# Start-up of the projection: mean square, token normalisation, high/low split of the first weight chunk and of the gate columns redistributed over Vector, Scalar and Pool

A Trainium2 kernel in raw Bass, reviewed for correctness before it was run.

## The reference

~~~python
import jax
import jax.numpy as jnp
from jax import lax
import numpy as np
D_MODEL = 1024
BATCH = 1
SEQ = 256
DEPTH = 1
ATTN_HEADS = 8
ATTN_HEAD_DIM = 64
ATTN_WIDTH = ATTN_HEADS * ATTN_HEAD_DIM
MOBA_BLOCK = 256
MOBA_TOP_K = 3
Q_BLOCK = 128
MLSTM_HEADS = 4
MLSTM_HEAD_DIM = 128
MLSTM_WIDTH = MLSTM_HEADS * MLSTM_HEAD_DIM
MLSTM_CHUNK = 128
CONV_WIDTH = 4
FFN_HIDDEN = -(-8 * D_MODEL // (3 * 256)) * 256
NORM_EPS = 1e-6
IN_SPLITS = (ATTN_WIDTH, ATTN_WIDTH, ATTN_WIDTH,
             MLSTM_WIDTH, MLSTM_WIDTH, MLSTM_WIDTH, MLSTM_WIDTH,
             MLSTM_HEADS, MLSTM_HEADS, D_MODEL, D_MODEL)
IN_WIDTH = sum(IN_SPLITS)
kernel_name = 'hybrid_moba_mlstm_swiglu'
def rms_norm(x, g):
    xf = x.astype(jnp.float32)
    y = xf * lax.rsqrt(jnp.mean(xf * xf, axis=-1, keepdims=True) + NORM_EPS)
    return (y * g.astype(jnp.float32)).astype(x.dtype)
def to_heads(t, n_heads):
    b, s, w = t.shape
    return t.reshape(b, s, n_heads, w // n_heads).transpose(0, 2, 1, 3)
def from_heads(t):
    b, h, s, d = t.shape
    return t.transpose(0, 2, 1, 3).reshape(b, s, h * d)
def causal_depthwise_conv(x, w):
    width = w.shape[0]
    s = x.shape[1]
    xp = jnp.pad(x, ((0, 0), (width - 1, 0), (0, 0)))
    y = xp[:, 0:s] * w[0]
    for j in range(1, width):
        y = y + xp[:, j:j + s] * w[j]
    return y
def moba_attention(q, k, v, slopes):
    b, h, s, d = q.shape
    n_blk = -(-s // MOBA_BLOCK)
    s_pad = n_blk * MOBA_BLOCK
    pad = ((0, 0), (0, 0), (0, s_pad - s), (0, 0))
    k_pad = jnp.pad(k, pad)
    v_pad = jnp.pad(v, pad)
    k_blk = k_pad.reshape(b, h, n_blk, MOBA_BLOCK, d)
    v_blk = v_pad.reshape(b, h, n_blk, MOBA_BLOCK, d)
    k_mean = jnp.mean(k_blk.astype(jnp.float32), axis=3)
    top_k = min(MOBA_TOP_K, n_blk)
    n_sel = top_k * MOBA_BLOCK
    n_q = s // Q_BLOCK
    q_chunks = jnp.moveaxis(q.reshape(b, h, n_q, Q_BLOCK, d), 2, 0)
    b_ix = jnp.arange(b)[:, None, None, None]
    h_ix = jnp.arange(h)[None, :, None, None]
    blk_ids = jnp.arange(n_blk)
    key_off = jnp.arange(MOBA_BLOCK)
    scale = d ** -0.5
    slope = slopes[None, :, None, None]
    def one_block(args):
        q_i, q_blk = args
        t = q_blk * Q_BLOCK + jnp.arange(Q_BLOCK)
        own = (q_blk * Q_BLOCK) // MOBA_BLOCK
        qf = q_i.astype(jnp.float32)
        gate = jnp.einsum('bhqd,bhnd->bhqn', qf, k_mean)
        gate = jnp.where(blk_ids < own, gate, -jnp.inf)
        _, idx = lax.top_k(gate, top_k)
        k_sel = k_blk[b_ix, h_ix, idx].reshape(b, h, Q_BLOCK, n_sel, d)
        v_sel = v_blk[b_ix, h_ix, idx].reshape(b, h, Q_BLOCK, n_sel, d)
        pos_sel = (idx[..., None] * MOBA_BLOCK + key_off).reshape(b, h, Q_BLOCK, n_sel)
        valid_sel = jnp.repeat(jnp.arange(top_k) < own, MOBA_BLOCK)
        s_sel = jnp.einsum('bhqd,bhqkd->bhqk', qf, k_sel.astype(jnp.float32)) * scale
        s_sel = s_sel - slope * (t[:, None] - pos_sel)
        s_sel = jnp.where(valid_sel, s_sel, -jnp.inf)
        k_own = lax.dynamic_slice_in_dim(k_pad, own * MOBA_BLOCK, MOBA_BLOCK, axis=2)
        v_own = lax.dynamic_slice_in_dim(v_pad, own * MOBA_BLOCK, MOBA_BLOCK, axis=2)
        pos_own = own * MOBA_BLOCK + key_off
        s_own = jnp.einsum('bhqd,bhkd->bhqk', qf, k_own.astype(jnp.float32)) * scale
        s_own = s_own - slope * (t[:, None] - pos_own[None, :])
        s_own = jnp.where(pos_own[None, :] <= t[:, None], s_own, -jnp.inf)
        p = jax.nn.softmax(jnp.concatenate([s_sel, s_own], axis=-1), axis=-1)
        o = (jnp.einsum('bhqk,bhqkd->bhqd', p[..., :n_sel], v_sel.astype(jnp.float32))
             + jnp.einsum('bhqk,bhkd->bhqd', p[..., n_sel:], v_own.astype(jnp.float32)))
        return o.astype(q.dtype)
    out = lax.map(one_block, (q_chunks, jnp.arange(n_q)))
    return jnp.moveaxis(out, 0, 2).reshape(b, h, s, d)
def mlstm_chunkwise(q, k, v, log_i, log_f):
    b, h, s, d = q.shape
    L = MLSTM_CHUNK
    nc = s // L
    def chunks(t):
        return jnp.moveaxis(t.reshape((b, h, nc, L) + t.shape[3:]), 2, 0)
    qf = q.astype(jnp.float32)
    kf = k.astype(jnp.float32) * (d ** -0.5)
    vf = v.astype(jnp.float32)
    bcum = jnp.moveaxis(jnp.cumsum(log_f.reshape(b, h, nc, L), axis=-1), 2, 0)
    causal = jnp.tril(jnp.ones((L, L), dtype=bool))
    def step(carry, xs):
        C, n, m = carry
        qc, kc, vc, ic, bc = xs
        dmat = bc[..., :, None] - bc[..., None, :] + ic[..., None, :]
        dmat = jnp.where(causal, dmat, -jnp.inf)
        inter = bc + m[..., None]
        m_t = jnp.maximum(inter, jnp.max(dmat, axis=-1))
        w_intra = jnp.exp(dmat - m_t[..., None])
        w_inter = jnp.exp(inter - m_t)
        sc = jnp.einsum('bhtd,bhsd->bhts', qc, kc) * w_intra
        num = (w_inter[..., None] * jnp.einsum('bhtd,bhde->bhte', qc, C)
               + jnp.einsum('bhts,bhse->bhte', sc, vc))
        den = w_inter * jnp.einsum('bhtd,bhd->bht', qc, n) + jnp.sum(sc, axis=-1)
        h_out = num / jnp.maximum(jnp.abs(den), jnp.exp(-m_t))[..., None]
        b_last = bc[..., -1]
        g = b_last[..., None] - bc + ic
        m_new = jnp.maximum(b_last + m, jnp.max(g, axis=-1))
        w_s = jnp.exp(g - m_new[..., None])
        decay = jnp.exp(b_last + m - m_new)
        C = decay[..., None, None] * C + jnp.einsum('bhs,bhsd,bhse->bhde', w_s, kc, vc)
        n = decay[..., None] * n + jnp.einsum('bhs,bhsd->bhd', w_s, kc)
        return (C, n, m_new), h_out
    init = (jnp.zeros((b, h, d, d), jnp.float32),
            jnp.zeros((b, h, d), jnp.float32),
            jnp.zeros((b, h), jnp.float32))
    _, hs = lax.scan(step, init, (chunks(qf), chunks(kf), chunks(vf), chunks(log_i), bcum))
    return jnp.moveaxis(hs, 0, 2).reshape(b, h, s, d)
def head_layer_norm(h, g):
    mu = jnp.mean(h, axis=-1, keepdims=True)
    var = jnp.mean(jnp.square(h - mu), axis=-1, keepdims=True)
    nh, dh = h.shape[1], h.shape[3]
    return (h - mu) * lax.rsqrt(var + NORM_EPS) * g.astype(jnp.float32).reshape(nh, dh)[None, :, None, :]
def setup_inputs(seed: int = 0) -> dict:
    key = jax.random.key(seed)
    ks = jax.random.split(key, 16)
    f32 = jnp.float32
    nrm = lambda k, shp: jax.random.normal(k, shp, f32)
    return {
        'x': nrm(ks[0], (BATCH, SEQ, D_MODEL)),
        'mix_norm_g': 1.0 + 0.02 * nrm(ks[1], (DEPTH, D_MODEL)),
        'w_in': nrm(ks[2], (DEPTH, D_MODEL, IN_WIDTH)) * D_MODEL ** -0.5,
        'conv_qk': nrm(ks[3], (DEPTH, CONV_WIDTH, 2 * MLSTM_WIDTH)) * CONV_WIDTH ** -0.5,
        'b_igate': 0.1 * nrm(ks[4], (DEPTH, MLSTM_HEADS)),
        'b_fgate': jnp.linspace(3.0, 6.0, MLSTM_HEADS, dtype=f32)[None, :] + 0.1 * nrm(ks[5], (DEPTH, MLSTM_HEADS)),
        'mlstm_norm_g': 1.0 + 0.02 * nrm(ks[6], (DEPTH, MLSTM_WIDTH)),
        'w_out_attn': nrm(ks[7], (DEPTH, ATTN_WIDTH, D_MODEL)) * ATTN_WIDTH ** -0.5,
        'w_out_mlstm': nrm(ks[8], (DEPTH, MLSTM_WIDTH, D_MODEL)) * MLSTM_WIDTH ** -0.5,
        'w_o': nrm(ks[9], (DEPTH, D_MODEL, D_MODEL)) * D_MODEL ** -0.5,
        'ffn_norm_g': 1.0 + 0.02 * nrm(ks[10], (DEPTH, D_MODEL)),
        'w_ffn_gate': nrm(ks[11], (DEPTH, D_MODEL, FFN_HIDDEN)) * D_MODEL ** -0.5,
        'w_ffn_up': nrm(ks[12], (DEPTH, D_MODEL, FFN_HIDDEN)) * D_MODEL ** -0.5,
        'w_ffn_down': nrm(ks[13], (DEPTH, FFN_HIDDEN, D_MODEL)) * FFN_HIDDEN ** -0.5,
        'final_norm_g': 1.0 + 0.02 * nrm(ks[14], (D_MODEL,)),
    }
def reference(x, mix_norm_g, w_in, conv_qk, b_igate, b_fgate, mlstm_norm_g,
              w_out_attn, w_out_mlstm, w_o, ffn_norm_g, w_ffn_gate, w_ffn_up,
              w_ffn_down, final_norm_g):
    f32 = jnp.float32
    slopes = jnp.exp2(-8.0 * jnp.arange(1, ATTN_HEADS + 1, dtype=f32) / ATTN_HEADS)
    split_points = np.cumsum(IN_SPLITS)[:-1].tolist()
    for layer in range(DEPTH):
        h = rms_norm(x, mix_norm_g[layer])
        proj = h @ w_in[layer]
        (q_a, k_a, v_a, q_m, k_m, v_m, o_m, i_m, f_m, g_a, g_m) = jnp.split(proj, split_points, axis=-1)
        y_a = from_heads(moba_attention(to_heads(q_a, ATTN_HEADS), to_heads(k_a, ATTN_HEADS),
                                        to_heads(v_a, ATTN_HEADS), slopes))
        qk_m = jax.nn.silu(causal_depthwise_conv(jnp.concatenate([q_m, k_m], axis=-1), conv_qk[layer]))
        q_m, k_m = jnp.split(qk_m, 2, axis=-1)
        log_i = (i_m.astype(f32) + b_igate[layer].astype(f32)).transpose(0, 2, 1)
        log_f = jax.nn.log_sigmoid(f_m.astype(f32) + b_fgate[layer].astype(f32)).transpose(0, 2, 1)
        h_m = mlstm_chunkwise(to_heads(q_m, MLSTM_HEADS), to_heads(k_m, MLSTM_HEADS),
                              to_heads(v_m, MLSTM_HEADS), log_i, log_f)
        h_m = h_m * jax.nn.sigmoid(to_heads(o_m, MLSTM_HEADS).astype(f32))
        y_m = from_heads(head_layer_norm(h_m, mlstm_norm_g[layer])).astype(x.dtype)
        merged = (jax.nn.sigmoid(g_a) * (y_a @ w_out_attn[layer])
                  + jax.nn.sigmoid(g_m) * (y_m @ w_out_mlstm[layer]))
        x = x + merged @ w_o[layer]
        h = rms_norm(x, ffn_norm_g[layer])
        x = x + (jax.nn.silu(h @ w_ffn_gate[layer]) * (h @ w_ffn_up[layer])) @ w_ffn_down[layer]
    return rms_norm(x, final_norm_g)
_drawn_inputs = setup_inputs
def setup_inputs(seed=0):
    import zlib
    import numpy as np
    out = dict(_drawn_inputs(seed))
    spreads = {}
    factors = {'mix_norm_g': 2.738,
     'b_igate': 64.0,
     'mlstm_norm_g': 5.43,
     'ffn_norm_g': 4.402,
     'final_norm_g': 8.265}
    for name, (base, spread) in spreads.items():
        noise = np.random.default_rng([zlib.crc32(name.encode()), seed]).standard_normal(out[name].shape)
        drawn = base * np.exp(spread * noise) if base else spread * noise
        out[name] = jnp.asarray(drawn.astype(out[name].dtype))
    for name, factor in factors.items():
        out[name] = (out[name] * factor).astype(out[name].dtype)
    return out
~~~

## The kernel before

This version passed the check below.

Parts that the change does not touch are left out, as marked.

~~~python
from contextlib import ExitStack
import concourse.bass as bass
from concourse import mybir
ALU = mybir.AluOpType
ACT = mybir.ActivationFunctionType
F32 = mybir.dt.float32
F32R = mybir.dt.float32r
BF16 = mybir.dt.bfloat16
P = 128
S = 256
T = S // P
D = 1024
KT = D // P
H_A, D_A = 8, 64
H_M, D_M = 4, 128
W_A, W_M = H_A * D_A, H_M * D_M
CONV = 4
F = 2816
EPS = 1e-6
MASKED = -1e30
LOWEST = -3.0e38
Q_A, K_A, V_A = 0, W_A, 2 * W_A
Q_M = 3 * W_A
K_M, V_M, O_M = Q_M + W_M, Q_M + 2 * W_M, Q_M + 3 * W_M
I_M = Q_M + 4 * W_M
G_A = I_M + 2 * H_M
G_M = G_A + D
CH = 2048
RAW = 3
RING = 6
BLOCKS = [Q_M, K_M, Q_A, K_A, V_A, V_M, O_M, G_A, G_A + 512, G_M, G_M + 512]
FEATURE_MAJOR = 4
GATES = 7
NB = len(BLOCKS)
C_OUT = 2 * NB
C_WO = C_OUT + 4
C_FFN = C_WO + 4
FG = F // 256
FIRST = 0
QUARTERS = tuple(slice(D // 4 * n, D // 4 * (n + 1)) for n in range(4))
HALVES = (slice(0, D // 2), slice(D // 2, D))
WARM = 23
AHEAD = 4
def slot_of(c):
    return c % RING
def build(nc, x, mix_norm_g, w_in, conv_qk, b_igate, b_fgate, mlstm_norm_g, w_out_attn,
# ... lines 47 to 56 left out
    with ExitStack() as ctx:
        def sb(name, shape, dt=F32):
            return ctx.enter_context(nc.sbuf_tensor(name, shape, dt))
        def sem(name):
            return ctx.enter_context(nc.semaphore(name))
# ... lines 62 to 122 left out
        pp = ctx.enter_context(nc.psum_tensor("pp", [P, 4, 512], F32))
        pa = ctx.enter_context(nc.psum_tensor("pa", [P, 4, 512], F32))
# ... lines 125 to 137 left out
        vec_loaded = sem("vec_loaded")
        wif_loaded = sem("wif_loaded")
        bif_loaded = sem("bif_loaded")
        gain_ffn_loaded = sem("gain_ffn_loaded")
        gain_fin_loaded = sem("gain_fin_loaded")
        x_reloaded = sem("x_reloaded")
        chunk_loaded = [sem(f"chunk_loaded{s}") for s in range(RAW)]
        hi_ready = sem("hi_ready")
        lo_ready = sem("lo_ready")
        chunk_used = sem("chunk_used")
        ones_set = sem("ones_set")
        pool_step = sem("pool_step")
        ident_set = sem("ident_set")
        wif_zeroed = sem("wif_zeroed")
        sel_set = sem("sel_set")
        sel_r_set = sem("sel_r_set")
        mrow_hi_set = sem("mrow_hi_set")
        mrow_lo_set = sem("mrow_lo_set")
        alibi_set = sem("alibi_set")
        sumsq_done = sem("sumsq_done")
        rstd_done = sem("rstd_done")
        normed = sem("normed")
        squares_warm = sem("squares_warm")
        first_half_loaded = sem("first_half_loaded")
        row_hi = [sem(f"row_hi{k}") for k in range(2)]
        first_half_lo = sem("first_half_lo")
        vec_turned = sem("vec_turned")
        vcol_set = sem("vcol_set")
        turned = sem("turned")
        hT_hi_set = sem("hT_hi_set")
        hT_lo_set = sem("hT_lo_set")
        wif_hi_set = sem("wif_hi_set")
        wif_lo_set = sem("wif_lo_set")
        wif_padded = sem("wif_padded")
        tile0_done = sem("tile0_done")
        proj_free = [sem(f"proj_free{s}") for s in range(2)]
        qk_rest = sem("qk_rest")
        tap3_done = sem("tap3_done")
        conv_step = sem("conv_step")
        silu_done = sem("silu_done")
        gates_done = sem("gates_done")
        gate_rows_set = sem("gate_rows_set")
        log_done = sem("log_done")
# ... lines 181 to 249 left out
        def _(sp):
            def load(c, src):
# ... lines 252 to 255 left out
                if c == 0:
                    sp.dma_start(as_source(w_raw[:, 0, 0:CH // 2], src), src[:, 0:2]).then_inc(first_half_loaded, 16)
                    sp.dma_start(as_source(w_raw[:, 0, CH // 2:CH], src), src[:, 2:4]).then_inc(chunk_loaded[0], 16)
                else:
                    sp.dma_start(as_source(w_raw[:, c % RAW, :], src), src).then_inc(chunk_loaded[c % RAW], 16)
            sp.dma_start(x_t[:, 0], x_d[:, 0]).then_inc(x_loaded[0], 16)
            sp.dma_start(x_t[:, 1], x_d[:, 1]).then_inc(x_loaded[1], 16)
            for c in range(C_FFN + 2):
                load(c, chunk_source(c))
                if c == 1:
# ... lines 266 to 268 left out
                    with nc.allow_non_contiguous_dma(reason="eight gate columns"):
                        sp.dma_start(wif_raw, w_in_k[:, :, I_M:I_M + 2 * H_M]).then_inc(wif_loaded, 16)
                if c == 25:
                    sp.wait_ge(prob_turned, H_A // 2)
# ... lines 273 to 278 left out
            with sp.Fori(0, (FG - 1) // 2) as i:
                for j in range(2):
# ... lines 281 to 284 left out
                    for r, src in enumerate(srcs):
# ... lines 286 to 288 left out
                        sp.dma_start(w_raw[:, slot, :].rearrange("p (k n) -> p k n", n=n), src
                                     ).then_inc(chunk_loaded[slot], 16)
            c = C_FFN + 2 + 3 * (FG - 1)
            load(c, down_k[:, 2 * (FG - 1):2 * FG, :])
            for ready, t, h in ((out00_ready, 0, 0), (out01_ready, 0, 1), (out11_ready, 1, 1)):
                sp.wait_ge(ready, 1)
                sp.dma_start(out_d[:, t, HALVES[h]], rb_t[:, t, HALVES[h]]).then_inc(stored, 16)
            sp.wait_ge(stored, 16 * 4)
        @block.gpsimd
        def _(pool):
            steps = [0]
            def link(ins):
                steps[0] += 1
                ins.then_inc(pool_step, 1)
                pool.wait_ge(pool_step, steps[0])
            def rsqrt(n):
                pool.wait_ge(sumsq_done, 2 * n - 3)
                link(nc.gpsimd.tensor_scalar(meansq[:, n:n + 1], sumsq[:, 2 * n:2 * n + 1], EPS, None, ALU.add))
                pool.wait_ge(sumsq_done, 2 * n - 2)
                link(nc.gpsimd.tensor_tensor(meansq[:, n:n + 1], meansq[:, n:n + 1],
                                             sumsq[:, 2 * n + 1:2 * n + 2], ALU.add))
                nc.gpsimd.tensor_tensor(rstd[:, n:n + 1], meansq[:, n:n + 1], minus_half[:, 0:1],
                                        ALU.pow).then_inc(rstd_done, 1)
            nc.gpsimd.memset(minus_half[:, :], -0.5).then_inc(squares_warm, 1)
            link(nc.gpsimd.memset(ident[:, :], 0.0))
            nc.gpsimd.affine_select(out=ident[:, :], in_=ident[:, :], compare_op=ALU.not_equal, fill=1.0,
                                    base=0, pattern=[[-1, P]], channel_multiplier=1).then_inc(ident_set, 1)
            nc.gpsimd.memset(wif_pad, 0.0).then_inc(wif_zeroed, 1)
            for t in range(T):
                pool.wait_ge(square_act, t + 1)
                pool.wait_ge(square_dve, t + 1)
                link(nc.gpsimd.tensor_tensor(meansq[:, t:t + 1], meansq[:, t:t + 1], sumsq[:, 2 * t:2 * t + 1],
                                             ALU.add))
                nc.gpsimd.tensor_tensor(rstd[:, t:t + 1], meansq[:, t:t + 1], minus_half[:, 0:1],
                                        ALU.pow).then_inc(rstd_done, 1)
            pool.wait_ge(hT_lo_set, 4)
            nc.gpsimd.memset(row_one, 1.0).then_inc(ones_set, 1)
            link(nc.gpsimd.memset(sel, 0.0))
            link(nc.gpsimd.affine_select(out=sel.rearrange("p (h n) -> p h n", h=H_M),
                                    in_=sel.rearrange("p (h n) -> p h n", h=H_M),
                                    compare_op=ALU.not_equal, fill=-1.0, base=0,
                                    pattern=[[-1, H_M], [0, P]], channel_multiplier=1))
            nc.gpsimd.affine_select(out=sel.rearrange("p (h n) -> p h n", h=H_M),
                                    in_=sel.rearrange("p (h n) -> p h n", h=H_M),
                                    compare_op=ALU.not_equal, fill=-1.0, base=-32,
                                    pattern=[[-1, H_M], [0, P]], channel_multiplier=1).then_inc(sel_set, 1)
            link(nc.gpsimd.iota(dist[:, 0:128], pattern=[[1, 128]], base=0, channel_multiplier=-1,
                                allow_small_or_imprecise_dtypes=True))
            link(nc.gpsimd.iota(dist[:, 128:384], pattern=[[1, 256]], base=-128, channel_multiplier=-1,
                                allow_small_or_imprecise_dtypes=True))
            for h in range(H_A):
                slope = 2.0 ** (-8.0 * (h + 1) / H_A)
                ins = nc.gpsimd.tensor_scalar(alibi[:, h, :], dist, slope * D_A ** 0.5, None, ALU.mult)
            link(ins)
            for lo in (0, 256):
                part = alibi[:, :, lo:lo + 128]
                nc.gpsimd.affine_select(out=part, in_=part, compare_op=ALU.is_ge, fill=MASKED, base=0,
                                        pattern=[[0, H_A], [-1, 128]], channel_multiplier=1
                                        ).then_inc(alibi_set, 1)
            pool.wait_ge(w_exp_done, 2 * H_M)
            for lo in (0, 256):
                part = wm[:, :, lo:lo + 128]
                nc.gpsimd.affine_select(out=part, in_=part, compare_op=ALU.is_ge, fill=0.0, base=0,
                                        pattern=[[0, H_M], [1, 128]], channel_multiplier=-1
                                        ).then_inc(w_masked, 1)
            pool.wait_ge(var_set, H_M)
            link(nc.gpsimd.tensor_scalar(lnv[:, :], mv[:, :, 1], EPS, None, ALU.add))
            nc.gpsimd.tensor_tensor(lnr[:, :], lnv[:, :], minus_half[:, :], ALU.pow).then_inc(lnr_set, 1)
            for n in range(2, 4):
                rsqrt(n)
            def out_gain(t, h):
                pool.wait_ge(x3_done[2 * t + h], 1)
                nc.gpsimd.tensor_tensor(rb_t[:, t, HALVES[h]], x_t[:, t, HALVES[h]], gain_fin[:, HALVES[h]], ALU.mult
                                        ).then_inc(gained[2 * t + h], 1)
            def out_rsqrt(t):
                pool.wait_ge(x3_meansq_set[t], 1)
                nc.gpsimd.tensor_tensor(rstd[:, 4 + t:5 + t], meansq[:, 4 + t:5 + t], minus_half[:, 0:1],
                                        ALU.pow).then_inc(rstd_done, 1)
            pool.wait_ge(gain_fin_loaded, 16)
            out_gain(0, 1)
            out_rsqrt(0)
            out_rsqrt(1)
        @block.scalar
        def _(act):
            def split_hi(c):
                act.wait_ge(chunk_loaded[c % RAW], 16 * (c // RAW + 1))
                if c >= RING:
                    act.wait_ge(chunk_used, c - RING + 1)
                nc.scalar.activation(w_hi[:, slot_of(c), :], w_raw[:, c % RAW, :], ACT.Copy).then_inc(hi_ready, 1)
            def square(n, h, wait, value):
                act.wait_ge(wait, value)
# ... lines 380 to 382 left out
                nc.scalar.activation(o_sb[:, half], x_t[:, n % 2, half], ACT.Square, scale=D ** -0.5,
                                     accum_out=sumsq[:, 2 * n + h:2 * n + h + 1]).then_inc(sumsq_done, 1)
            def turn_hi(e, t, banks):
                for b in range(2):
                    act.wait_ge(turned, 2 * e + b + 1)
                    nc.scalar.activation(hT_hi[:, 4 * b:4 * b + 4, t * P:(t + 1) * P],
                                         banks[b].rearrange("p (k n) -> p k n", k=4), ACT.Copy).then_inc(hT_hi_set, 1)
            def tap3(n):
                act.wait_ge(chunk_used, max(n + 1, 2))
# ... lines 392 to 422 left out
            def copy_pT(p):
# ... lines 424 to 428 left out
                for e in range(2):
                    ins = nc.scalar.activation(pT[:, e, :], pa[:, 2 + e, 0:384], ACT.Copy)
                ins.then_inc(pT_set, 1)
            def ya_hi(p):
                act.wait_ge(pv_done, p + 1)
                nc.scalar.activation(yT_hi[:, p, :], pa[:, 0, 0:S], ACT.Copy).then_inc(ya_hi_set, 1)
            def norm_half1(t):
                act.wait_ge(rstd_done, t + 1)
                nc.scalar.activation(rb_t[:, t, HALVES[1]], x_t[:, t, HALVES[1]], ACT.Copy, scale=rstd[:, t:t + 1]
                                     ).then_inc(half1_normed, 1)
            def xT_hi(k):
                act.wait_ge(turned, k + 1)
                nc.scalar.activation(hT_hi[:, k, :], xT[k], ACT.Copy, scale=gcol[:, k:k + 1]).then_inc(hT_hi_set, 1)
            act.dma_start(gain_rows, mix_norm_g.rearrange("a (k p) -> (a k) p", p=P)).then_inc(gain_loaded, 16)
            act.wait_ge(squares_warm, 1)
            nc.scalar.activation(sinv[:, 0:8], minus_half[:, :], ACT.Square)
            act.dma_start(vec_rows[0:4, :], mlstm_norm_g.rearrange("a (h p) -> (a h) p", p=P)).then_inc(vec_loaded, 16)
            act.dma_start(vec_rows[4:36, :], conv_qk.rearrange("a j (f p) -> (a j f) p", p=P)).then_inc(vec_loaded, 16)
            for t in range(T):
                act.wait_ge(x_loaded[t], 16)
                if t:
                    act.wait_ge(square_act, 1)
                nc.scalar.activation(o_sb[:, 0:512], x_t[:, t, HALVES[0]], ACT.Square, scale=D ** -0.5,
                                     accum_out=sumsq[:, 2 * t:2 * t + 1]).then_inc(square_act, 1)
            norm_half1(0)
            act.wait_ge(first_half_loaded, 16)
            nc.scalar.activation(w_hi[:, 0, 0:512], w_raw[:, 0, 0:512], ACT.Copy).then_inc(row_hi[0], 1)
            act.wait_ge(gcol_set, 1)
            for k in range(4):
                xT_hi(k)
            act.wait_ge(chunk_loaded[0], 16)
            nc.scalar.activation(w_hi[:, 0, CH // 2:CH], w_raw[:, 0, CH // 2:CH], ACT.Copy).then_inc(hi_ready, 1)
            norm_half1(1)
            split_hi(1)
            for k in range(4, KT):
                xT_hi(k)
            for c in range(2, AHEAD):
                split_hi(c)
                if c == 2:
                    act.wait_ge(wif_padded, 2)
                    nc.scalar.activation(wif[:, :, 0:36], wif_pad, ACT.Copy).then_inc(wif_hi_set, 1)
                    nc.scalar.activation(wif[:, :, 36:64], wif_pad[:, :, 4:32], ACT.Copy).then_inc(wif_hi_set, 1)
            for c in range(C_OUT):
                if c == 1:
                    act.wait_ge(sel_set, 1)
                    nc.scalar.activation(sel_r, sel, ACT.Copy).then_inc(sel_r_set, 1)
                    nc.scalar.activation(m_rows, sel[:, 0:S], ACT.Copy, scale=0.0).then_inc(sel_r_set, 1)
                if c == 3:
                    act.wait_ge(scans_done, 1)
                    nc.scalar.activation(m_rows[0:H_M, :], row_m, ACT.Copy).then_inc(mrow_hi_set, 1)
                    nc.scalar.activation(row_e, row_e, ACT.Exp, scale=-1.0).then_inc(exp_m_done, 1)
                if c in (4, 5):
# ... lines 481 to 572 left out
            def hidden(i, g):
# ... lines 574 to 576 left out
                if i is not FIRST:
                    act.wait_ge(a_lo_set, i * 2 + (g - 1))
                nc.scalar.activation(two(hid), pa[:, 0:2, S:2 * S], ACT.Copy).then_inc(gate_rest, 1)
                act.wait_ge(chunk_used, i * 6 + (C_FFN + 3 * g + 1))
                nc.scalar.activation(two(up_sum), pa[:, 2:4, S:2 * S], ACT.Copy).then_inc(up_rest, 1)
                act.wait_ge(gate_summed, i * 2 + g)
                nc.scalar.activation(hid[:, g % 2, :], hid[:, g % 2, :], ACT.Silu).then_inc(silu_f_done, 1)
# ... lines 584 to 590 left out
            with act.Fori(1, (FG - 1) // 2) as i:
                for j in range(2):
                    c = C_FFN + 2 + 3 * j
                    for r in range(3):
                        act.wait_ge(chunk_loaded[(c + r) % RAW], i * 32 + 16 * ((c + r) // RAW + 1))
                        act.wait_ge(chunk_used, i * 6 + (c + r - RING + 1))
                        nc.scalar.activation(w_hi[:, slot_of(c + r), :], w_raw[:, (c + r) % RAW, :], ACT.Copy
                                             ).then_inc(hi_ready, 1)
                    hidden(i, j)
            split_hi(C_FFN + 2 + 3 * (FG - 1))
            hidden((FG - 1) // 2, 0)
            def out_square(n, ready, cols):
# ... lines 603 to 605 left out
                nc.scalar.activation(o_sb[:, 0:cols.stop - cols.start], x_t[:, n // 2, cols], ACT.Square, scale=D ** -0.5,
                                     accum_out=sumsq[:, 8 + n:9 + n]).then_inc(x3_squares, 1)
            def out_scale(t, h, ready):
                act.wait_ge(gained[2 * t + h], 1)
                act.wait_ge(rstd_done, 5 + t)
                nc.scalar.activation(rb_t[:, t, HALVES[h]], rb_t[:, t, HALVES[h]], ACT.Copy, scale=rstd[:, 4 + t:5 + t]
                                     ).then_inc(ready, 1)
# ... lines 613 to 619 left out
            act.wait_ge(out10_ready, 1)
            act.dma_start(out_d[:, 1, HALVES[0]], rb_t[:, 1, HALVES[0]]).then_inc(stored, 16)
        @block.vector
        def _(dve):
            steps = [0]
            def link(ins):
                steps[0] += 1
                ins.then_inc(dve_step, 1)
                dve.wait_ge(dve_step, steps[0])
            def split_lo(c):
                dve.wait_ge(hi_ready, c + 1)
                nc.vector.tensor_tensor(w_lo[:, slot_of(c), :], w_raw[:, c % RAW, :],
                                        w_hi[:, slot_of(c), :].bitcast(F32), ALU.subtract).then_inc(lo_ready, 1)
            def turn_lo(e, t, banks):
                for b, bank in enumerate(banks):
# ... lines 635 to 651 left out
            def qk_sum(c):
# ... lines 653 to 655 left out
                nc.vector.tensor_tensor(qk_a[:, ft:ft + 2, :], pp[:, 2 * h:2 * h + 2, 0:S], qk_a[:, ft:ft + 2, :],
                                        ALU.add).then_inc(proj_free[h], 1)
            def score_w(h):
                dve.wait_ge(qk_m_done, h + 1)
                if h == 0:
                    dve.wait_ge(w_masked, 2)
                nc.vector.scalar_tensor_tensor(out=wm[:, h, :], in0=pa[:, h % 2, 0:384], scalar=D_M ** -0.5,
                                               in1=wm[:, h, :], op0=ALU.mult, op1=ALU.mult).then_inc(w_ready, 1)
            def score_max(p):
                dve.wait_ge(alibi_set, 2)
# ... lines 666 to 677 left out
                nc.vector.tensor_scalar(nsmax[:, 4 * p:4 * p + 4], smax[:, 4 * p:4 * p + 4], -D_A ** -0.5, None,
                                        ALU.mult).then_inc(nsmax_set, 1)
            def prob_scale(p):
                dve.wait_ge(exp_done, p + 1)
# ... lines 682 to 716 left out
            def merge(t, n):
# ... lines 718 to 726 left out
                link(nc.vector.tensor_tensor(rb_t[part], (pa, pp)[t][:, 2 * n + 1, :], rb_t[part], ALU.mult))
                nc.vector.tensor_tensor(ra_t[part], ra_t[part], rb_t[part], ALU.add).then_inc(merged, 1)
            def residual(t, n, bank, done, value, ready):
                half = slice(512 * n, 512 * (n + 1))
                dve.wait_ge(done, value)
                nc.vector.tensor_tensor(x_t[:, t, half], bank, x_t[:, t, half], ALU.add).then_inc(ready, 1)
            def norm(n, gain):
                t = n % 2
                dve.wait_ge(rstd_done, n + 1)
                for h in range(2):
                    half = slice(512 * h, 512 * (h + 1))
                    nc.vector.scalar_tensor_tensor(out=rb_t[:, t, half], in0=x_t[:, t, half],
                                                   scalar=rstd[:, n:n + 1], in1=gain[:, half],
                                                   op0=ALU.mult, op1=ALU.mult).then_inc(normed, 1)
            def xT_lo(k):
                dve.wait_ge(hT_hi_set, k + 1)
                nc.vector.scalar_tensor_tensor(out=hT_lo[:, k, :], in0=xT[k], scalar=gcol[:, k:k + 1],
                                               in1=hT_hi[:, k, :].bitcast(F32), op0=ALU.mult, op1=ALU.subtract
                                               ).then_inc(hT_lo_set, 1)
            for t in range(T):
                if t:
                    dve.wait_ge(gain_turned, 1)
                    nc.vector.tensor_copy(gcol[:, :], pa[:, 3, 0:KT]).then_inc(gcol_set, 1)
                    dve.wait_ge(square_dve, 1)
                dve.wait_ge(x_loaded[t], 16)
                nc.vector.tensor_tensor_reduce(
                    out=o_sb[:, 512:1024], in0=x_t[:, t, HALVES[1]], in1=x_t[:, t, HALVES[1]], scale=1.0 / D,
                    scalar=EPS, op0=ALU.mult, op1=ALU.add, accum_out=meansq[:, t:t + 1]).then_inc(square_dve, 1)
            for t in range(T):
                dve.wait_ge(rstd_done, t + 1)
                nc.vector.tensor_scalar(rb_t[:, t, HALVES[0]], x_t[:, t, HALVES[0]], rstd[:, t:t + 1], None,
                                        ALU.mult).then_inc(half0_normed, 1)
            dve.wait_ge(first_half_loaded, 16)
            nc.vector.tensor_copy(w_hi[:, 0, 512:1024], w_raw[:, 0, 512:1024]).then_inc(row_hi[1], 1)
            dve.wait_ge(gcol_set, 1)
            for k in range(4):
                xT_lo(k)
            dve.wait_ge(row_hi[0], 1)
            dve.wait_ge(row_hi[1], 1)
            nc.vector.tensor_tensor(w_lo[:, 0, 0:CH // 2], w_raw[:, 0, 0:CH // 2],
                                    w_hi[:, 0, 0:CH // 2].bitcast(F32), ALU.subtract).then_inc(first_half_lo, 1)
            dve.wait_ge(hi_ready, 1)
            nc.vector.tensor_tensor(w_lo[:, 0, CH // 2:CH], w_raw[:, 0, CH // 2:CH],
                                    w_hi[:, 0, CH // 2:CH].bitcast(F32), ALU.subtract).then_inc(lo_ready, 1)
            for k in range(4, KT):
                xT_lo(k)
            for c in range(1, AHEAD):
                split_lo(c)
                if c == 2:
                    dve.wait_ge(vec_turned, 1)
                    nc.vector.tensor_copy(vcol[:, :], pa[:, 3, 0:36]).then_inc(vcol_set, 1)
                    dve.wait_ge(wif_hi_set, 1)
                    nc.vector.tensor_tensor(wif[:, :, 64:100], wif_pad, wif[:, :, 0:36].bitcast(F32), ALU.subtract
                                            ).then_inc(wif_lo_set, 1)
                if c == 1:
                    dve.wait_ge(wif_loaded, 16)
                    dve.wait_ge(wif_zeroed, 1)
                    nc.vector.tensor_copy(wif_pad[:, :, 0:4], wif_raw[:, :, 0:4]).then_inc(wif_padded, 1)
                    nc.vector.tensor_copy(wif_pad[:, :, 32:36], wif_raw[:, :, 4:8]).then_inc(wif_padded, 1)
            for c in range(C_OUT):
                if c == 1:
                    dve.wait_ge(gates_done, 1)
                    dve.wait_ge(bif_loaded, 32)
                    nc.vector.tensor_scalar(row_i, pa[0:H_M, 2, 0:S], b_if[:, 0:1], None, ALU.add)
                    link(nc.vector.tensor_scalar(row_f, pa[32:32 + H_M, 2, 0:S], b_if[:, 1:2], None, ALU.add))
                    nc.vector.tensor_tensor(row_i, pa[64:64 + H_M, 2, 0:S], row_i, ALU.add)
                    link(nc.vector.tensor_tensor(row_f, pa[96:96 + H_M, 2, 0:S], row_f, ALU.add))
                    nc.vector.scalar_tensor_tensor(out=row_l, in0=row_f, scalar=-1.0, in1=row_f, op0=ALU.mult,
                                                   op1=ALU.min).then_inc(gate_rows_set, 1)
                if c == 2:
                    dve.wait_ge(log_done, 1)
                    dve.wait_ge(ones_set, 1)
                    link(nc.vector.scalar_tensor_tensor(out=row_f, in0=row_f, scalar=0.0, in1=row_l,
                                                        op0=ALU.min, op1=ALU.subtract))
                    link(nc.vector.tensor_tensor_scan(row_b, row_one, row_f, 0.0, ALU.mult, ALU.add))
                    link(nc.vector.tensor_tensor(row_i, row_i, row_b, ALU.subtract))
                    link(nc.vector.tensor_tensor_scan(row_m, row_one, row_i, 0.0, ALU.mult, ALU.max))
                    nc.vector.tensor_tensor(row_e, row_b, row_m, ALU.add).then_inc(scans_done, 1)
                    dve.wait_ge(mrow_hi_set, 1)
                    dve.wait_ge(sel_r_set, 2)
# ... lines 807 to 912 left out
            first = hid[:, 0, :].rearrange("p (t n) -> p t n", t=T)
            nc.vector.tensor_tensor(first, pa[:, 2:4, 256:512], first, ALU.mult).then_inc(prod_done, 1)
            split_lo(C_FFN + 6)
            dve.wait_ge(a_hi_set, 1)
# ... lines 917 to 919 left out
            def hidden(i, g):
                def two(ap):
                    return ap[:, g % 2, :].rearrange("p (f n) -> p f n", f=2)
                dve.wait_ge(gate_rest, i * 2 + g)
                nc.vector.tensor_tensor(two(hid), pa[:, 0:2, 0:S], two(hid), ALU.add).then_inc(gate_summed, 1)
                dve.wait_ge(up_rest, i * 2 + g)
                nc.vector.tensor_tensor(two(up_sum), pa[:, 2:4, 0:S], two(up_sum), ALU.add).then_inc(up_summed, 1)
                dve.wait_ge(silu_f_done, i * 2 + g + 1)
                dve.wait_ge(up_summed, i * 2 + g)
# ... lines 929 to 935 left out
            with dve.Fori(1, (FG - 1) // 2) as i:
                for j in range(2):
                    c = C_FFN + 2 + 3 * j
                    for r in range(3):
                        dve.wait_ge(hi_ready, i * 6 + (c + r + 1))
                        nc.vector.tensor_tensor(w_lo[:, slot_of(c + r), :], w_raw[:, (c + r) % RAW, :],
                                                w_hi[:, slot_of(c + r), :].bitcast(F32), ALU.subtract
# ... lines 943 to 946 left out
            def out_meansq(t, squares, first, rest):
                dve.wait_ge(x3_squares, squares)
                nc.vector.scalar_tensor_tensor(out=meansq[:, 4 + t:5 + t], in0=first, scalar=EPS, in1=rest,
                                               op0=ALU.add, op1=ALU.add).then_inc(x3_meansq_set[t], 1)
            dve.wait_ge(gain_fin_loaded, 16)
            residual(0, 0, pp[:, 0, :], ffn_out_done, 1, x3_done[0])
# ... lines 953 to 961 left out
            dve.wait_ge(ffn_out_done, 5)
            nc.vector.tensor_tensor(x_t[last], pa[:, 0, 0:D // 4], x_t[last], ALU.add).then_inc(x3_done[3], 1)
            dve.wait_ge(x3_done[3], 1)
            dve.wait_ge(x3_squares, 3)
            nc.vector.tensor_tensor_reduce(
                out=o_sb[:, 512:512 + D // 4], in0=x_t[last], in1=x_t[last], scale=1.0 / D, scalar=sumsq[:, 10:11],
                op0=ALU.mult, op1=ALU.add, accum_out=meansq[:, 5:6]).then_inc(x3_rest_square, 1)
            dve.wait_ge(x3_rest_square, 1)
            out_meansq(1, 4, sumsq[:, 11:12], meansq[:, 5:6])
            nc.vector.tensor_tensor(rb_t[:, 1, HALVES[0]], x_t[:, 1, HALVES[0]], gain_fin[:, HALVES[0]], ALU.mult
                                    ).then_inc(gained[2], 1)
            dve.wait_ge(rstd_done, 6)
            nc.vector.scalar_tensor_tensor(out=rb_t[:, 1, HALVES[1]], in0=x_t[:, 1, HALVES[1]], scalar=rstd[:, 5:6],
                                           in1=gain_fin[:, HALVES[1]], op0=ALU.mult, op1=ALU.mult
                                           ).then_inc(out11_ready, 1)
        @block.tensor
        def _(pe):
# ... lines 979 to 1009 left out
            def token_product(o, aT_hi, aT_lo, k, t, w, s, start, stop):
                tok = slice(t * P, (t + 1) * P)
                mm(o, aT_hi[:, k, tok], w_hi[:, s, w], start=start, stop=False)
                mm(o, aT_lo[:, k, tok], w_hi[:, s, w], start=False, stop=False)
                return mm(o, aT_hi[:, k, tok], w_lo[:, s, w], start=False, stop=stop)
            def turn(src, banks, halves):
                for b, bank in enumerate(banks):
                    pe.wait_ge(normed, halves + b + 1)
                    for k in range(4):
                        n = 4 * b + k
                        ins = nc.tensor.transpose(bank[:, k * P:(k + 1) * P], src[:, n * P:(n + 1) * P], ident[:, :])
                    ins.then_inc(turned, 1)
            pe.wait_ge(ident_set, 1)
            for n in range(WARM):
                if n == WARM // 2:
                    pe.wait_ge(gain_loaded, 16)
                    nc.tensor.transpose(pa[:, 3, 0:KT], gain_rows, ident[0:KT, 0:KT]).then_inc(gain_turned, 1)
                nc.tensor.transpose(pp[:, 0, 0:P], ident[:, :], ident[:, :])
            pe.wait_ge(gcol_set, 1)
            def turn_x(t, h):
                pe.wait_ge((half0_normed, half1_normed)[h], t + 1)
                for k in range(4 * h, 4 * h + 4):
                    ins = nc.tensor.transpose(xT[k][:, t * P:(t + 1) * P], rb_t[:, t, k * P:(k + 1) * P], ident[:, :])
                    if t == 1:
                        ins.then_inc(turned, 1)
            turn_x(0, 0)
            turn_x(0, 1)
            turn_x(1, 0)
            def gates():
                pe.wait_ge(wif_hi_set, 2)
                pe.wait_ge(wif_lo_set, 1)
                for k in range(KT):
                    mm(pa[0:100, 2, 0:S], wif[:, k, :], hT_hi[:, k, :], start=(k == 0), stop=False)
                    ins = mm(pa[0:100, 2, 0:S], wif[:, k, :], hT_lo[:, k, :], start=False, stop=(k == KT - 1))
                ins.then_inc(gates_done, 1)
            def gate_columns():
                pe.wait_ge(scans_done, 1)
                pe.wait_ge(sel_r_set, 2)
                pe.wait_ge(mrow_lo_set, 1)
                for h in range(H_M):
                    ins = mm(pa[:, 2 + h // 2, (h % 2) * S:(h % 2 + 1) * S], sel_r[:, h * P:(h + 1) * P], m_rows,
# ... lines 1051 to 1114 left out
                mm(pa[:, 1, n:2 * n], wm[:, h, P:S], vm[:, 0, h, :], start=True, stop=False)
                mm(pa[:, 1, n:2 * n], wm[:, h, S:384], vm[:, 1, h, :], start=False, stop=True).then_inc(num_done, 1)
            def ym_turn():
                pe.wait_ge(y_normed, 1)
                pe.wait_ge(pT_set, 4)
                for b in range(2):
                    for f in range(2):
                        for t in range(T):
                            h = 2 * b + f
                            ins = nc.tensor.transpose(pa[:, 2 + b, f * S + t * P:f * S + (t + 1) * P],
                                                      o_t[:, t, h * D_M:(h + 1) * D_M], ident[:, :])
                    ins.then_inc(ym_turned, 1)
            for c in range(C_OUT):
                b, h = divmod(c, 2)
                if c >= 2:
                    pe.wait_ge(lo_ready, c + 1)
                if c < 2:
                    for k in range(4 * c, 4 * c + 4):
                        if k < 2:
                            pe.wait_ge(row_hi[k], 1)
                        elif k in (2, 4):
                            pe.wait_ge(hi_ready, c + 1)
                        pe.wait_ge(hT_hi_set, k + 1)
                        all_tiles(c, w_hi, hT_hi, k)
                        pe.wait_ge(hT_lo_set, k + 1)
                        all_tiles(c, w_hi, hT_lo, k)
                    if c == 0:
                        turn_x(1, 1)
                    else:
                        pe.wait_ge(vec_loaded, 32)
                        nc.tensor.transpose(pa[:, 3, 0:36], vec_rows, ident[0:36, 0:36]).then_inc(vec_turned, 1)
                    for k in range(4 * c, 4 * c + 4):
                        if k == 0:
                            pe.wait_ge(first_half_lo, 1)
                        elif k in (2, 4):
                            pe.wait_ge(lo_ready, c + 1)
                        ins = all_tiles(c, w_lo, hT_hi, k)
                    ins.then_inc(chunk_used, 1)
                elif b == 1:
# ... lines 1154 to 1312 left out
_INS = ['x', 'mix_norm_g', 'w_in', 'conv_qk', 'b_igate', 'b_fgate', 'mlstm_norm_g', 'w_out_attn',
        'w_out_mlstm', 'w_o', 'ffn_norm_g', 'w_ffn_gate', 'w_ffn_up', 'w_ffn_down', 'final_norm_g']
def kernel(**inputs):
# ... lines 1316 to 1320 left out
    for name in _INS:
        a = np.ascontiguousarray(inputs[name])
        arrays[f"in_{name}"] = a
        args.append(nc.dram_tensor(f"in_{name}", a.shape, mybir.dt.from_np(a.dtype), kind="ExternalInput").ap())
    args.append(nc.dram_tensor("out_x", (1, S, D), F32, kind="ExternalOutput").ap())
# ... lines 1326 to 1328 left out
~~~

## The change

The change shortens the path from the input loads to the first projection matmuls. Vector adds the two halves of the mean square itself, so Pool only takes the power, and the first half of token tile 1 is normalised in quarters so that its transposes can start earlier. The high part of weight chunk 0 is now made in four 512-column rows, three on Vector and one on Scalar. Scalar can then reach `xT_hi` and chunk 1 sooner, and the gate-column padding moves ahead of the second half of `xT_lo`.

~~~diff
--- before.py
+++ after.py
@@ -158,9 +158,11 @@
         rstd_done = sem("rstd_done")
         normed = sem("normed")
         squares_warm = sem("squares_warm")
         first_half_loaded = sem("first_half_loaded")
-        row_hi = [sem(f"row_hi{k}") for k in range(2)]
+        row_hi = [sem(f"row_hi{k}") for k in range(3)]
+        meansq_set = sem("meansq_set")
+        quarter_normed = sem("quarter_normed")
         first_half_lo = sem("first_half_lo")
         vec_turned = sem("vec_turned")
         vcol_set = sem("vcol_set")
         turned = sem("turned")
@@ -314,12 +316,9 @@
             nc.gpsimd.affine_select(out=ident[:, :], in_=ident[:, :], compare_op=ALU.not_equal, fill=1.0,
                                     base=0, pattern=[[-1, P]], channel_multiplier=1).then_inc(ident_set, 1)
             nc.gpsimd.memset(wif_pad, 0.0).then_inc(wif_zeroed, 1)
             for t in range(T):
-                pool.wait_ge(square_act, t + 1)
-                pool.wait_ge(square_dve, t + 1)
-                link(nc.gpsimd.tensor_tensor(meansq[:, t:t + 1], meansq[:, t:t + 1], sumsq[:, 2 * t:2 * t + 1],
-                                             ALU.add))
+                pool.wait_ge(meansq_set, t + 1)
                 nc.gpsimd.tensor_tensor(rstd[:, t:t + 1], meansq[:, t:t + 1], minus_half[:, 0:1],
                                         ALU.pow).then_inc(rstd_done, 1)
             pool.wait_ge(hT_lo_set, 4)
             nc.gpsimd.memset(row_one, 1.0).then_inc(ones_set, 1)
@@ -450,15 +449,14 @@
                     act.wait_ge(square_act, 1)
                 nc.scalar.activation(o_sb[:, 0:512], x_t[:, t, HALVES[0]], ACT.Square, scale=D ** -0.5,
                                      accum_out=sumsq[:, 2 * t:2 * t + 1]).then_inc(square_act, 1)
             norm_half1(0)
+            act.wait_ge(gcol_set, 1)
+            xT_hi(0)
             act.wait_ge(first_half_loaded, 16)
-            nc.scalar.activation(w_hi[:, 0, 0:512], w_raw[:, 0, 0:512], ACT.Copy).then_inc(row_hi[0], 1)
-            act.wait_ge(gcol_set, 1)
-            for k in range(4):
+            nc.scalar.activation(w_hi[:, 0, 512:1024], w_raw[:, 0, 512:1024], ACT.Copy).then_inc(row_hi[1], 1)
+            for k in range(1, 4):
                 xT_hi(k)
-            act.wait_ge(chunk_loaded[0], 16)
-            nc.scalar.activation(w_hi[:, 0, CH // 2:CH], w_raw[:, 0, CH // 2:CH], ACT.Copy).then_inc(hi_ready, 1)
             norm_half1(1)
             split_hi(1)
             for k in range(4, KT):
                 xT_hi(k)
@@ -751,39 +749,52 @@
                 dve.wait_ge(x_loaded[t], 16)
                 nc.vector.tensor_tensor_reduce(
                     out=o_sb[:, 512:1024], in0=x_t[:, t, HALVES[1]], in1=x_t[:, t, HALVES[1]], scale=1.0 / D,
                     scalar=EPS, op0=ALU.mult, op1=ALU.add, accum_out=meansq[:, t:t + 1]).then_inc(square_dve, 1)
-            for t in range(T):
-                dve.wait_ge(rstd_done, t + 1)
-                nc.vector.tensor_scalar(rb_t[:, t, HALVES[0]], x_t[:, t, HALVES[0]], rstd[:, t:t + 1], None,
-                                        ALU.mult).then_inc(half0_normed, 1)
+                dve.wait_ge(square_act, t + 1)
+                dve.wait_ge(square_dve, t + 1)
+                nc.vector.tensor_tensor(meansq[:, t:t + 1], meansq[:, t:t + 1], sumsq[:, 2 * t:2 * t + 1], ALU.add
+                                        ).then_inc(meansq_set, 1)
+            dve.wait_ge(rstd_done, 1)
+            nc.vector.tensor_scalar(rb_t[:, 0, HALVES[0]], x_t[:, 0, HALVES[0]], rstd[:, 0:1], None, ALU.mult
+                                    ).then_inc(half0_normed, 1)
+            dve.wait_ge(rstd_done, 2)
+            for n in range(2):
+                nc.vector.tensor_scalar(rb_t[:, 1, QUARTERS[n]], x_t[:, 1, QUARTERS[n]], rstd[:, 1:2], None, ALU.mult
+                                        ).then_inc(quarter_normed, 1)
             dve.wait_ge(first_half_loaded, 16)
-            nc.vector.tensor_copy(w_hi[:, 0, 512:1024], w_raw[:, 0, 512:1024]).then_inc(row_hi[1], 1)
+            nc.vector.tensor_copy(w_hi[:, 0, 0:512], w_raw[:, 0, 0:512]).then_inc(row_hi[0], 1)
             dve.wait_ge(gcol_set, 1)
-            for k in range(4):
-                xT_lo(k)
+            xT_lo(0)
+            dve.wait_ge(chunk_loaded[0], 16)
+            nc.vector.tensor_copy(w_hi[:, 0, 1024:1536], w_raw[:, 0, 1024:1536]).then_inc(row_hi[2], 1)
+            xT_lo(1)
+            nc.vector.tensor_copy(w_hi[:, 0, 1536:CH], w_raw[:, 0, 1536:CH]).then_inc(hi_ready, 1)
+            xT_lo(2)
+            xT_lo(3)
             dve.wait_ge(row_hi[0], 1)
             dve.wait_ge(row_hi[1], 1)
             nc.vector.tensor_tensor(w_lo[:, 0, 0:CH // 2], w_raw[:, 0, 0:CH // 2],
                                     w_hi[:, 0, 0:CH // 2].bitcast(F32), ALU.subtract).then_inc(first_half_lo, 1)
+            dve.wait_ge(row_hi[2], 1)
             dve.wait_ge(hi_ready, 1)
             nc.vector.tensor_tensor(w_lo[:, 0, CH // 2:CH], w_raw[:, 0, CH // 2:CH],
                                     w_hi[:, 0, CH // 2:CH].bitcast(F32), ALU.subtract).then_inc(lo_ready, 1)
+            dve.wait_ge(wif_loaded, 16)
+            dve.wait_ge(wif_zeroed, 1)
+            nc.vector.tensor_copy(wif_pad[:, :, 0:4], wif_raw[:, :, 0:4]).then_inc(wif_padded, 1)
+            nc.vector.tensor_copy(wif_pad[:, :, 32:36], wif_raw[:, :, 4:8]).then_inc(wif_padded, 1)
             for k in range(4, KT):
                 xT_lo(k)
             for c in range(1, AHEAD):
                 split_lo(c)
                 if c == 2:
                     dve.wait_ge(vec_turned, 1)
                     nc.vector.tensor_copy(vcol[:, :], pa[:, 3, 0:36]).then_inc(vcol_set, 1)
+                if c == 1:
                     dve.wait_ge(wif_hi_set, 1)
                     nc.vector.tensor_tensor(wif[:, :, 64:100], wif_pad, wif[:, :, 0:36].bitcast(F32), ALU.subtract
                                             ).then_inc(wif_lo_set, 1)
-                if c == 1:
-                    dve.wait_ge(wif_loaded, 16)
-                    dve.wait_ge(wif_zeroed, 1)
-                    nc.vector.tensor_copy(wif_pad[:, :, 0:4], wif_raw[:, :, 0:4]).then_inc(wif_padded, 1)
-                    nc.vector.tensor_copy(wif_pad[:, :, 32:36], wif_raw[:, :, 4:8]).then_inc(wif_padded, 1)
             for c in range(C_OUT):
                 if c == 1:
                     dve.wait_ge(gates_done, 1)
                     dve.wait_ge(bif_loaded, 32)
@@ -1026,10 +1037,15 @@
                     nc.tensor.transpose(pa[:, 3, 0:KT], gain_rows, ident[0:KT, 0:KT]).then_inc(gain_turned, 1)
                 nc.tensor.transpose(pp[:, 0, 0:P], ident[:, :], ident[:, :])
             pe.wait_ge(gcol_set, 1)
             def turn_x(t, h):
-                pe.wait_ge((half0_normed, half1_normed)[h], t + 1)
+                if h == 1:
+                    pe.wait_ge(half1_normed, t + 1)
+                elif t == 0:
+                    pe.wait_ge(half0_normed, 1)
                 for k in range(4 * h, 4 * h + 4):
+                    if t == 1 and k in (0, 2):
+                        pe.wait_ge(quarter_normed, k // 2 + 1)
                     ins = nc.tensor.transpose(xT[k][:, t * P:(t + 1) * P], rb_t[:, t, k * P:(k + 1) * P], ident[:, :])
                     if t == 1:
                         ins.then_inc(turned, 1)
             turn_x(0, 0)
@@ -1129,11 +1145,11 @@
                 if c >= 2:
                     pe.wait_ge(lo_ready, c + 1)
                 if c < 2:
                     for k in range(4 * c, 4 * c + 4):
-                        if k < 2:
+                        if k < 3:
                             pe.wait_ge(row_hi[k], 1)
-                        elif k in (2, 4):
+                        elif k < 5:
                             pe.wait_ge(hi_ready, c + 1)
                         pe.wait_ge(hT_hi_set, k + 1)
                         all_tiles(c, w_hi, hT_hi, k)
                         pe.wait_ge(hT_lo_set, k + 1)
~~~

## The check

The check is the build for the chip, then a run in the instruction-level simulator with its race detector on. The run must end, and the outputs must be finite and agree with the reference within bounds. The ways it can end:

A. it passes
B. a data race: two accesses to the same memory (SBUF, PSUM or DRAM) that nothing orders, a PSUM bank conflict among them
C. a semaphore race: a wait that different increments can meet, or an increment or clear that is not ordered with a wait and can change what the wait sees
D. deadlock or hang: instructions wait on each other for ever, whether the build finds the cycle, the simulator stops, or the run times out
E. NaN or inf turns up in an output or on the way
F. wrong values: finite, but they differ from the reference by more than the check allows
G. a read of memory that was never written or still holds another tile's data, or an access out of bounds
H. the build refuses the kernel: no space, an operand or instruction that the hardware rules do not allow, or a check of the builder such as low-precision accumulation
I. the chip stops the program with an error

## The review, before the run

**`hi_ready` (most risk).** Before, only Scalar raised it, so value n meant that Scalar's high parts of chunks 0 to n-1 were made. Now Vector raises it once, on `w_hi[:, 0, 1536:CH]`, and Scalar raises it from `split_hi(1)` on. Two waits ask for the value 1. They are Tensor's at c = 0, k = 3 (`elif k < 5: pe.wait_ge(hi_ready, c + 1)`) and Vector's `dve.wait_ge(hi_ready, 1)` before the second-half subtraction.

The question is whether Scalar's first increment is ordered after Vector's. Before `split_hi(1)`, beside its earlier waits for `squares_warm`, `x_loaded` and `square_act`, Scalar waits for:
- `gcol_set` 1
- `turned` 1 to 4
- `first_half_loaded`
- `rstd_done` 2
- `chunk_loaded[1]` 16

`turned` 4 needs `quarter_normed` 2, which Vector raises before any of its chunk 0 copies. In the lines shown, chunk 1's load needs nothing from Vector. Vector's last copy stands behind `chunk_loaded[0]` and `xT_lo(1)`, and Scalar waits for neither. The two increments are therefore unordered, and either can bring the value to 1.

If Scalar's comes first, Tensor reads row 3 of `w_hi` before it is written. Vector subtracts without its own copy being known complete. With likely timing the copy wins, because chunk 1 is a later 1 MiB load. Nothing enforces that, and a race detector need not see the bad order happen. Waiting for 2 is sound for `split_lo(1)`; the value 1 is the ambiguous one. The other rows have a semaphore each in `row_hi`, but row 3 does not.

**Mean square.** Vector waits `square_act` t+1 and `square_dve` t+1 before the in-place add. Pool waits `meansq_set` t+1. Safe. Pool's read of `minus_half` stays ordered through `squares_warm`, Scalar's `square_act`, Vector and `meansq_set`. `steps` in `link` is counted at build time, so dropping two links is harmless.

**Quarters.** Each is 256 columns, which is two transposes. k = 0 waits `quarter_normed` 1 and k = 2 waits 2. Tile 0 waits `half0_normed` 1. Second halves still wait `half1_normed` t+1. Safe, provided no hidden line waits for `half0_normed` 2.

**Rows 0 to 2 of chunk 0.** Rows 0 and 2 come from Vector and row 1 from Scalar, each with its own semaphore. Tensor waits `row_hi[k]` for k < 3. The first-half subtraction waits for `row_hi[0]` and `row_hi[1]`. Column ranges match four rows of 512. Safe.

**Loads.** Vector waits `chunk_loaded[0]` 16. Scalar's next use of that slot waits 32, for chunk 3. The guard on reloading the slot is not shown, but `lo_ready` 1 still follows all readers of `w_raw` slot 0. Safe as far as shown.

**Gate columns.** The padding waits `wif_loaded` and `wif_zeroed`. The subtraction waits `wif_hi_set` 1, and Scalar raises that only after `wif_padded` 2, so Vector's own writes are ordered too. Columns 64:100 do not meet Scalar's 36:64.

**Deadlock.** At c = 1 Vector waits for Scalar to pass `split_hi(2)`. That needs chunk 2 and `turned` 8. `turned` 8 needs `half1_normed` 2 and Tensor's c = 0 high products, which need `hT_lo_set` 4. All of that lies before Vector's wait. No cycle.

**PSUM.** The order of writes and reads of `xT` still goes through `turned`, `hT_hi_set` and `hT_lo_set`. Finer quarters add no new pair of accesses. Safe.

**Numerics and space.** The sums and roundings are the same. Three more semaphores and no new memory.

Least trust: the two waits for `hi_ready` 1 with producers on two engines.

A 0.20, B 0.07, C 0.66, D 0.03, E 0.005, F 0.01, G 0.015, H 0.005, I 0.005

Forecast: C.

## The result

The version failed with a semaphore race.

~~~text
SemaphoreRace: Activation (I-289) increments semaphore 118:hi_ready from 1 to 2 and is not ordered after DVE (I-721)'s wait for it >= 1, which can be met by DVE (I-711) (incremented it to 1) and also by this update: on hardware the wait may pass after either.
~~~

## The repair

A later version passed the same check. Against the failing version:

~~~diff
--- before.py
+++ after.py
@@ -451,18 +451,19 @@
                                      accum_out=sumsq[:, 2 * t:2 * t + 1]).then_inc(square_act, 1)
             norm_half1(0)
             act.wait_ge(gcol_set, 1)
             xT_hi(0)
             act.wait_ge(first_half_loaded, 16)
             nc.scalar.activation(w_hi[:, 0, 512:1024], w_raw[:, 0, 512:1024], ACT.Copy).then_inc(row_hi[1], 1)
             for k in range(1, 4):
                 xT_hi(k)
             norm_half1(1)
+            act.wait_ge(hi_ready, 1)
             split_hi(1)
             for k in range(4, KT):
                 xT_hi(k)
             for c in range(2, AHEAD):
                 split_hi(c)
                 if c == 2:
                     act.wait_ge(wif_padded, 2)
                     nc.scalar.activation(wif[:, :, 0:36], wif_pad, ACT.Copy).then_inc(wif_hi_set, 1)
                     nc.scalar.activation(wif[:, :, 36:64], wif_pad[:, :, 4:32], ACT.Copy).then_inc(wif_hi_set, 1)
~~~

## Why

**The fault.** `hi_ready` counts the chunks of `w_hi` that are ready. Before the change, every increment in the shown code came from Scalar, in program order, so the value 1 could only mean chunk 0. The change gives the first increment to Vector:

`nc.vector.tensor_copy(w_hi[:, 0, 1536:CH], w_raw[:, 0, 1536:CH]).then_inc(hi_ready, 1)`

Scalar's first increment is now the one in `split_hi(1)`. The wait that the message names, `dve.wait_ge(hi_ready, 1)` before the second-half subtraction, is meant for Vector's copy only.

**How the message comes about.** In the simulated run Vector's copy (I-711) took the semaphore from 0 to 1. Scalar's activation (I-289) took it from 1 to 2, and as Scalar's first increment it must be the one in `split_hi(1)`. I-721 carries Vector's wait for 1. So the run itself had the intended order. The detector objects because nothing forces it.

Before `split_hi(1)` Scalar has waited for `gcol_set`, `first_half_loaded`, `turned` up to 4 and `rstd_done` 2, and then for `chunk_loaded[1]`. The Vector work behind `turned` 4 ends with `quarter_normed` 2, which precedes the chunk 0 copies. Vector's copy stands behind `chunk_loaded[0]` and `xT_lo(1)`, and Scalar waits for neither. Had Scalar's increment come first, it would have met the wait for 1 in place of the copy.

**The repair.** It is one line, `act.wait_ge(hi_ready, 1)` directly before `split_hi(1)`. In the shown code Scalar has raised `hi_ready` nowhere earlier and Vector raises it once, so this wait can be met only by Vector's copy. The 0-to-1 step is then always Vector's, and the 1-to-2 step Scalar's. Vector's wait for 1, and Tensor's wait for 1 at c = 0, k = 3, now imply that row 3 is written.

Vector's wait may still look late and see 2, but 2 includes the copy. The passing run shows that the check accepts this. Scalar's increment need not follow the wait itself, only the increment that the wait was written for.

This cures the ambiguity and does not merely silence the check. It adds no cycle. Vector's copy needs `hT_hi_set` 2 for `xT_lo(1)`, and Scalar raises that in `xT_hi(0)` and `xT_hi(1)`, before the new wait. The printed repair has no other changed line. What the wait costs in time is not shown.

**Not settled.** The message names one wait. Whether the detector would also have objected to Tensor's wait for 1 is open. Tensor reaches that wait only after `pe.wait_ge(hT_lo_set, k + 1)` at k = 2. That needs the third `xT_lo`, which Vector issues after the copy. Giving row 3 a semaphore of its own would need the counts in `split_lo`, in the `hi_ready` wait of Vector's loop and in Tensor's waits changed as well; not run.

## On a chip

Wrong data looks unlikely on a chip: Tensor's read of row 3 already stands behind `hT_lo_set` 3, which Vector raises after the copy, and three Vector instructions lie between the copy and the second-half subtraction. This rests on the code and on the Trainium skill, "VectorE: DVE Perf Modes", where one intervening Vector instruction removed the measured stale reads on the same engine. For Tensor's read it is assumed that the completion of the later Vector instruction covers the copy. It was not run on a chip. The semaphore ambiguity itself is real there too, and a later change that moved those instructions could expose it.

## The review in hindsight

The review chose the right letter and the right semaphore. The step that decided it was listing what Scalar waits for before `split_hi(1)` and finding that "Vector's last copy stands behind `chunk_loaded[0]` and `xT_lo(1)`, and Scalar waits for neither." It also said rightly that a detector need not see the bad order, and in the run the order was the good one.

The stated harm was wrong: "If Scalar's comes first, Tensor reads row 3 of `w_hi` before it is written." Tensor's other waits were not checked. At k = 2 it has already passed `pe.wait_ge(hT_lo_set, k + 1)` with the value 3, and Vector raises the third `hT_lo_set` in `xT_lo(2)`, issued after the copy.

The subtraction is likewise separated from the copy, by `xT_lo(2)`, `xT_lo(3)` and the first-half subtraction. So Tensor's read stood behind more than the ambiguous wait, while the subtraction had only instructions in between and no other wait for the copy; the tool named Vector's wait.

## What to carry to other kernels

When work moves to another engine, list every increment of the semaphore it carries and ask of each wait which increments could meet it. A counter raised by two engines stands for an order only if one set of increments alone can meet each wait on it; ordering each engine's increment after the one before it is one way to get that. A run in the good order does not prove that the order is enforced: this detector objected although the increments came as intended. A wait by the later producer on the earlier value, placed just before its own first increment, restored the meaning here.
